# A change to a kernel

A Trainium2 kernel in Tile. Each change is traced through the code before it is run; then its result is given, and at the end why.

## The inputs

From the reference program:

~~~python
D_MODEL = 1024
BATCH = 1
SEQ = 1024
DEPTH = 2
CTX_LEN = 256
GRID_W = 64
Q_BLOCK = 128
ROPE_THETA = 10000.0
NORM_EPS = 1e-6
N_MIXERS = 2
GQA_HEADS = 16
GQA_KV_HEADS = 4
GQA_GROUP = GQA_HEADS // GQA_KV_HEADS
GQA_HEAD_DIM = 64
GQA_WIDTH = GQA_HEADS * GQA_HEAD_DIM
GQA_KV_WIDTH = GQA_KV_HEADS * GQA_HEAD_DIM
GQA_IN_COLS = 2 * GQA_KV_WIDTH + 2 * GQA_WIDTH
GQA_CTX_COLS = 2 * GQA_KV_WIDTH
MLA_HEADS = 16
MLA_NOPE = 64
MLA_ROPE = 32
MLA_V = 64
MLA_Q_LORA = 384
MLA_KV_LORA = 256
MLA_WIDTH = MLA_HEADS * MLA_V
MLA_CTX_COLS = MLA_KV_LORA + MLA_ROPE
MLA_IN_COLS = MLA_CTX_COLS + MLA_Q_LORA + MLA_WIDTH
kernel_name = "hybrid_gqa_mla_diffusion_block"
_drawn_inputs = setup_inputs
def setup_inputs(seed: int = 0) -> dict:
    key = jax.random.key(seed)
    ks = jax.random.split(key, 24)
    D = D_MODEL
    return {
        "x": _normal(ks[0], (BATCH, SEQ, D), 1.0),
        "c": _normal(ks[1], (BATCH, D), 1.0),
        "ctx": _normal(ks[2], (BATCH, CTX_LEN, D), 1.0),
        "c_ctx": _normal(ks[3], (D,), 1.0),
        "l0_w_mod": _normal(ks[4], (D, 3 * D), 0.5 * D ** -0.5),
        "l0_b_mod": _normal(ks[5], (3 * D,), 0.01),
        "l0_norm": _gain(ks[6], D),
        "l0_w_in": _normal(ks[7], (D, GQA_IN_COLS), D ** -0.5),
        "l0_q_norm": _gain(ks[8], GQA_HEAD_DIM),
        "l0_k_norm": _gain(ks[9], GQA_HEAD_DIM),
        "l0_w_out": _normal(ks[10], (GQA_WIDTH, D), GQA_WIDTH ** -0.5),
        "l1_w_mod": _normal(ks[11], (D, 3 * D), 0.5 * D ** -0.5),
        "l1_b_mod": _normal(ks[12], (3 * D,), 0.01),
        "l1_norm": _gain(ks[13], D),
        "l1_w_in": _normal(ks[14], (D, MLA_IN_COLS), D ** -0.5),
        "l1_kv_a_norm": _gain(ks[15], MLA_KV_LORA),
        "l1_w_kv_b": _normal(ks[16], (MLA_KV_LORA, MLA_HEADS * (MLA_NOPE + MLA_V)), MLA_KV_LORA ** -0.5),
        "l1_q_a_norm": _gain(ks[17], MLA_Q_LORA),
        "l1_w_q_b": _normal(ks[18], (MLA_Q_LORA, MLA_HEADS * (MLA_NOPE + MLA_ROPE)), MLA_Q_LORA ** -0.5),
        "l1_q_norm": _gain(ks[19], MLA_NOPE + MLA_ROPE),
        "l1_k_nope_norm": _gain(ks[20], MLA_NOPE),
        "l1_k_rope_norm": _gain(ks[21], MLA_ROPE),
        "l1_w_out": _normal(ks[22], (MLA_WIDTH, D), MLA_WIDTH ** -0.5),
    }
def setup_inputs(seed=0):
    import zlib
    import numpy as np
    out = dict(_drawn_inputs(seed))
    spreads = {}
    factors = {'ctx': 8.0,
     'c_ctx': 3.369,
     'l0_b_mod': 8.0,
     'l0_norm': 8.0,
     'l0_q_norm': 8.0,
     'l0_k_norm': 8.0,
     'l1_b_mod': 8.0,
     'l1_norm': 8.0,
     'l1_kv_a_norm': 8.0,
     'l1_q_a_norm': 8.0,
     'l1_w_q_b': 4.025,
     'l1_q_norm': 8.0,
     'l1_k_nope_norm': 8.0,
     'l1_k_rope_norm': 21.726}
    for name, (base, spread) in spreads.items():
        noise = np.random.default_rng([zlib.crc32(name.encode()), seed]).standard_normal(out[name].shape)
        drawn = base * np.exp(spread * noise) if base else spread * noise
        out[name] = __import__('jax').numpy.asarray(drawn.astype(out[name].dtype))
    for name, factor in factors.items():
        out[name] = (out[name] * factor).astype(out[name].dtype)
    return out
~~~

## The kernel

This version passes the check below. Parts that the changes do not touch are left out, as marked.

~~~python
from contextlib import ExitStack
import numpy as np
import concourse.bass as bass
import concourse.tile as tile
from concourse import mybir
from concourse.masks import make_identity
from concourse._compat import with_exitstack
F32 = mybir.dt.float32
F32R = mybir.dt.float32r
BF16 = mybir.dt.bfloat16
AF = mybir.ActivationFunctionType
ALU = mybir.AluOpType
AX = mybir.AxisListType
PSUM = bass.MemoryType.PSUM
DRAM = bass.MemoryType.DRAM
P = 128
D = 1024
KT = D // P
NL = 1024
NC = 256
NT = NL + NC
TL = NL // P
TT = NT // P
EPS = 1e-6
HALF = 512
def raw(ap):
    return ap.bitcast(F32)
@with_exitstack
def hybrid_kernel(ctx: ExitStack, tc: tile.TileContext, ins: dict, out: bass.AP, dbg=None):
    nc = tc.nc
    pe, act, dve, pool, sp = nc.tensor, nc.scalar, nc.vector, nc.gpsimd, nc.sync
    x_in = ins["x"][0]
    ctx_in = ins["ctx"][0]
# ... lines 34 to 40 stand in the diff
    pool.memset(mhalf, -0.5)
    x1d = dram.tile([NT, D], F32, name="x1d")
    gated = [dram.tile([2, D], F32, name=f"gated{i}") for i in range(2)]
    q0h = dram.tile([8, P, NT], F32, name="q0h")
    q0l = dram.tile([8, P, NT], F32, name="q0l")
    k0h = dram.tile([2, P, NT], F32, name="k0h")
# ... lines 47 to 56 left out
    sgd = [dram.tile([8, P, NT], F32, name="sgd0"), dram.tile([8, P, NL], F32, name="sgd1")]
    od = [dram.tile([8, P, NT], F32, name="od0"), dram.tile([8, P, NL], F32, name="od1")]
# ... lines 59 to 61 left out
    def mm3(ps, lh, ll, rh, rl, ks, first=True, last=True):
        ks = list(ks)
# ... lines 64 to 67 left out
    def staged(items, *stages):
        items = list(items)
        held = {}
        for t in range(len(items) + len(stages) - 1):
            for j, stage in enumerate(stages):
                i = t - j
                if 0 <= i < len(items):
                    held[i] = stage(items[i], held.get(i))
    def rstd_of(small, ss, n, tag):
        w = ss.shape[-1]
        ms = small.tile([P, w], F32, name=tag + "_ms", tag=tag + "_ms")
        dve.tensor_scalar(ms, ss, 1.0 / n, EPS, op0=ALU.mult, op1=ALU.add)
        rs = small.tile([P, w], F32, name=tag + "_rs", tag=tag + "_rs")
        pool.tensor_tensor(rs, ms, mhalf[:, :w], op=ALU.pow)
        return rs
    def ring_pair(dtype=F32R):
# ... lines 84 to 90 stand in the diff
        src = w[:, c0:c0 + cols].rearrange("(k p) n -> p k n", p=P)
        wid = min(cols, 1024)
        step = max(1, 1024 // cols)
        for k in range(0, kt, step):
            for c in range(0, cols, wid):
                n = min(step, kt - k)
                r = rawp.tile([P, 1024], F32, name="wraw", tag="wraw")
# ... lines 98 to 105 stand in the diff
    colsT = const.tile([P, 2, 32], F32, name="colsT")
# ... lines 107 to 145 stand in the diff
                sp.dma_start(brow[r:r + 1, :], ins[f"l{l}_b_mod"][2 * D:].rearrange("(o n) -> o n", o=1))
            pg = ps_mod.tile([4, 1024], F32, name="pg", tag="pm")[:2, :]
            for n in range(2):
                ns = slice(n * 512, (n + 1) * 512)
                pe.matmul(pg[:, ns], lhsT=fold, rhs=row[:, ns], start=True, stop=True)
# ... lines 151 to 153 left out
        t = ps_tp.tile([P, 512], F32, name="tp", tag="tp")
# ... lines 155 to 157 left out
        bias = colsT[:, l, 8 * sec:8 * sec + 8].unsqueeze(2).broadcast_to([P, KT, 2])
        if sec == 0:
            dve.tensor_tensor(Bv[l], tv, bias, op=ALU.add)
        else:
            nw = colsT[:, l, 24:32].unsqueeze(2).broadcast_to([P, KT, 2])
# ... lines 163 to 182 stand in the diff
        for k2 in range(KT // 2):
            t = ps_tp.tile([P, 512], F32, name="tp", tag="tp")
            for kk in range(2):
                for j in range(2):
                    k = 2 * k2 + kk
                    pe.transpose(t[:, kk * 256 + j * P: kk * 256 + (j + 1) * P], xs[j][:, k * P:(k + 1) * P], ident)
            h = tmpp.tile([P, 512], F32, name="hmod", tag="w512")
            for kk in range(2):
                k = 2 * k2 + kk
                dve.tensor_scalar(h[:, kk * 256:(kk + 1) * 256], t[:, kk * 256:(kk + 1) * 256],
                                  A[l][:, k, cond:cond + 1], Bv[l][:, k, cond:cond + 1], op0=ALU.mult, op1=ALU.add)
# ... lines 194 to 200 stand in the diff
        return (lambda k: hh[:, k, cs]), (lambda k: hl[:, k, cs])
    def alloc_hT(stl, stc, l):
        lat = stl.enter_context(tc.tile_pool(name=f"hlat{l}", bufs=1, reuse_waits="tile"))
        cxt = stc.enter_context(tc.tile_pool(name=f"hctx{l}", bufs=1, reuse_waits="tile"))
        return ((lat.tile([P, KT, NL], F32R, name="hh"), lat.tile([P, KT, NL], F32R, name="hl")),
                (cxt.tile([P, KT, NC], F32R, name="hhc"), cxt.tile([P, KT, NC], F32R, name="hlc")))
    def gate_slice(l, c, m, s0, n, w, hT, ps_mm, wk):
        hh, hl = hT[0 if s0 < NL else 1]
        hs = slice(s0 % NL, s0 % NL + n)
        ms = slice(m * P, (m + 1) * P)
        ps = ps_mm.tile([P, 512], F32, name="mm", tag="mm")
        mm3(ps[:, :n], lambda k: w[0][:, k, ms], lambda k: w[1][:, k, ms],
            lambda k: hh[:, k, hs], lambda k: hl[:, k, hs], range(KT))
        th = wk.tile([P, 512], F32, name="gth", tag="w512")
        act.activation(th[:, :n], ps[:, :n], AF.Tanh, scale=0.5)
        dve.scalar_tensor_tensor(th[:, :n], th[:, :n], 1.0, ps[:, :n], op0=ALU.add, op1=ALU.mult)
        sp.dma_start(sgd[l][4 * c + m, :, s0:s0 + n], th[:, :n])
    class Attention:
        def __init__(self, l, units, ops):
            self.l, self.units, self.ops = l, units, ops
            self.state = {}
            self.maxq, self.mainq = [], []
            for u in units:
                ms = [("lat", i) for i in range(8)] if u["kind"] == "lat" else []
                ms += [("ctx", 0), ("ctx", 1)]
# ... lines 226 to 247 stand in the diff
                vs = {}
                for kt in u["kts"]:
                    a = self.vp.tile([P, self.ops["vw"]], F32R, name="vh", tag="vh")
                    b = self.vp.tile([P, self.ops["vw"]], F32R, name="vl", tag="vl")
                    sp.dma_start(raw(a), vdh[self.l][u["vg"], kt])
# ... lines 253 to 297 left out
            ps = self.ps_s.tile([P, 1024], F32, name="st", tag="st")
# ... lines 299 to 310 left out
        def do_av(self, u, kt, ph, pl):
# ... lines 312 to 316 left out
            vh, vl = s["v"][kt]
            for src, v, f, e in ((ph, vh, True, False), (ph, vl, False, False), (pl, vh, False, True)):
                for n in range(2):
                    c0 = u["vcol"][n]
                    pe.matmul(s["av"][n], lhsT=v[:, c0:c0 + P], rhs=src[:, n * 512:(n + 1) * 512],
# ... lines 322 to 384 stand in the diff
            cond = 0 if tt < TL else 1
            if cond not in gb:
                gb[cond] = gp.tile([P, D], F32, name="gb", tag="gb")
                sp.dma_start(gb[cond], gated[l][cond:cond + 1, :].broadcast_to([P, D]))
            xt = xp.tile([P, D], F32, name="xt", tag="xt")
            sp.dma_start(xt, resid(tt))
            oh = op.tile([P, KT, P], F32R, name="oh", tag="oh")
            ol = op.tile([P, KT, P], F32R, name="ol", tag="ol")
            for ks in (slice(0, KT - 1), slice(KT - 1, KT)):
                sp.dma_start(raw(ol[:, ks, :]), od[l][ks, :, cs].rearrange("k p n -> p k n"))
                act.copy(oh[:, ks, :], raw(ol[:, ks, :]))
                dve.tensor_sub(ol[:, ks, :], raw(ol[:, ks, :]), raw(oh[:, ks, :]))
            ys = [ps_y.tile([P, 512], F32, name="y", tag="mm") for _ in range(2)]
            return oh, ol, xt, ys
        def mult(t, ks, first, last):
            oh, ol, xt, ys = t
            for n, (wh, wl) in enumerate(ws):
                mm3(ys[n], lambda k: oh[:, k, :], lambda k: ol[:, k, :],
                    lambda k: wh[:, k, :], lambda k: wl[:, k, :], ks, first, last)
        def add(tt, t):
            oh, ol, xt, ys = t
            cond = 0 if tt < TL else 1
            for n in range(2):
# ... lines 408 to 416 stand in the diff
            mult(ready[tt], range(KT - 1, KT), False, True)
            sink(tt, add(tt, ready[tt]))
        for tt in range(together, nt):
            t = load(tt)
            mult(t, range(KT), True, True)
            sink(tt, add(tt, t))
    w_in0 = ins["l0_w_in"]
    st0 = ExitStack()
    stP = ExitStack()
    ps_mm = stP.enter_context(tc.tile_pool(name="psmm0", bufs=3, space=PSUM, reuse_waits="tile"))
    stT = ExitStack()
    ps_tp = stT.enter_context(tc.tile_pool(name="pstp0", bufs=3, space=PSUM, reuse_waits="tile"))
    ps_mod = stT.enter_context(tc.tile_pool(name="psmod0", bufs=1, space=PSUM, reuse_waits="tile"))
    right = dict(side="right", reuse_waits="tile")
# ... lines 431 to 437 stand in the diff
    xs_all = {}
    def load_pair(pair):
        xs_all[pair] = []
        for j in range(2):
            tt = 2 * pair + j
            xt = xp.tile([P, D], F32, name="xt", tag="xt")
            src = x_in[tt * P:(tt + 1) * P, :] if tt < TL else ctx_in[(tt - TL) * P:(tt - TL + 1) * P, :]
            sp.dma_start(xt, src)
# ... lines 446 to 483 stand in the diff
        sq = wk.tile([P, 512], F32, name="sq", tag="w512")
        act.activation(sq[:, :n], ps, AF.Square)
        ss = small.tile([P, 8], F32, name="hss", tag="hss")
        dve.reduce_sum(ss[:, :nh], sq[:, :n].rearrange("p (h d) -> p h d", d=64), axis=AX.X)
        rs = rstd_of(small, ss[:, :nh], 64, f"h{nh}")
        pv = ps.rearrange("p (h d) -> p h d", d=64)
        t1 = wk.tile([P, 512], F32, name="t1", tag="w512")
        t1v = t1[:, :n].rearrange("p (h d) -> p h d", d=64)
        if tt < TL:
            dve.tensor_tensor(t1v, pv, cw[:, tt, :].unsqueeze(1).broadcast_to([P, nh, 64]), op=ALU.mult)
            t2 = wk.tile([P, 512], F32, name="t2", tag="w512")
            p5 = ps.rearrange("p (h a s d) -> p h a s d", a=2, s=2, d=16)
            o5 = t2[:, :n].rearrange("p (h a s d) -> p h a s d", a=2, s=2, d=16)
            sv = sw[:, tt, :].rearrange("p (a s d) -> p a s d", a=2, s=2)
            for s_ in range(2):
                dve.tensor_tensor(o5[:, :, :, s_, :], p5[:, :, :, 1 - s_, :],
                                  sv[:, :, s_, :].unsqueeze(1).broadcast_to([P, nh, 2, 16]), op=ALU.mult)
            pool.tensor_add(t1[:, :n], t1[:, :n], t2[:, :n])
        else:
            dve.tensor_tensor(t1v, pv, w.unsqueeze(1).broadcast_to([P, nh, 64]), op=ALU.mult)
        dve.tensor_tensor(t1v, t1v, rs.unsqueeze(2).broadcast_to([P, nh, 64]), op=ALU.mult)
        return t1
    def head_store(qn, nh, tt, dst_h, dst_l, pair0):
        tp = ps_tp.tile([P, 512], F32, name="tp", tag="tp")
        npair = nh // 2
        for j in range(npair):
            pe.transpose(tp[:, j * P:(j + 1) * P], qn[:, j * P:(j + 1) * P], ident)
        th = sg2.tile([P, 4, P], F32R, name="th", tag="th")
        tl = sg2.tile([P, 4, P], F32R, name="tl", tag="tl")
        split(th[:, :npair, :], tl[:, :npair, :], tp[:, :npair * P].rearrange("p (a n) -> p a n", n=P))
        cs = slice(tt * P, (tt + 1) * P)
        sp.dma_start(dst_h[pair0:pair0 + npair, :, cs].rearrange("a p n -> p a n"), raw(th[:, :npair, :]))
        sp.dma_start(dst_l[pair0:pair0 + npair, :, cs].rearrange("a p n -> p a n"), raw(tl[:, :npair, :]))
    def proj_tile(tt, w, cols):
        ps = ps_mm.tile([P, 512], F32, name="mm", tag="mm")
        lh, ll = h_cols(hT, tt)
        mm3(ps[:, :cols], lh, ll, lambda k: w[0][:, k, :], lambda k: w[1][:, k, :], range(KT))
        return ps
    vsth = tab.tile([P, 4, 3, 64], F32R, name="vsth")
# ... lines 523 to 529 stand in the diff
        ps = proj_tile(tt, wkv, 512)
        kn = head_norm(ps[:, :256], 4, tt, tabs["k"])
        split(vsth[:, :, 1, :], vstl[:, :, 1, :], ps[:, 256:512].rearrange("p (h d) -> p h d", d=64))
        sp.dma_start(vdh[0][:, tt].rearrange("g p n -> p g n"), raw(vsth).rearrange("p g a b -> p g (a b)"))
        sp.dma_start(vdl[0][:, tt].rearrange("g p n -> p g n"), raw(vstl).rearrange("p g a b -> p g (a b)"))
        if tt % 2 == 0 and tt + 2 < TT:
# ... lines 536 to 556 stand in the diff
        r = slice(64 * (g % 2), 64 * (g % 2) + 64)
        lat = u["kind"] == "lat"
        if at.kcache.get("g") != g:
            KA = kp.tile([P, NT], F32R, name="KA", tag="KA")
            KB = kp.tile([65, NT], F32R, name="KB", tag="KB")
            ks = slice(0 if lat else NL, NT)
# ... lines 563 to 585 left out
        return dict(KA=KA, KB=KB, QA=QA, QB=QB, mq=QA, mk=KA, crow=QB[64:65, :])
    def l0_scores(s, kt):
        ks = slice(kt * P, (kt + 1) * P)
# ... lines 589 to 597 left out
    for g in (3, 0, 1, 2):
        units.append(dict(kind="ctx", g=g, vg=g, vcol=(64, 0), kts=[8, 9]))
    def gate_path(l, c, w, hT, nt, ps_mm, wk):
        for m in range(4):
            for s0 in range(0, nt, 512):
# ... lines 603 to 626 stand in the diff
        gp = st.enter_context(tc.tile_pool(name="gp0", bufs=1, **right))
# ... lines 628 to 637 stand in the diff
                sp.dma_start(x1d[tt * P:(tt + 1) * P, :], xt)
            norm_rows(xt, small)
            xs_of.setdefault(tt // 2, []).append(xt)
            if tt % 2 == 0:
# ... lines 642 to 651 stand in the diff
        mm3(ps[:, :cols], lh, ll, lambda k: w[0][:, k, :], lambda k: w[1][:, k, :], range(KT))
        return ps
    def bcast(tab, name, n):
        t = tab.tile([P, n], F32, name="bc_" + name)
        sp.dma_start(t, ins[name].rearrange("(o d) -> o d", o=1).broadcast_to([P, n]))
# ... lines 657 to 664 left out
        tab = st.enter_context(tc.tile_pool(name="tab1a", bufs=1, **right))
        wk = st.enter_context(tc.tile_pool(name="wk1b", bufs=6, **right))
        sg2 = st.enter_context(tc.tile_pool(name="stg1a", bufs=2, **right))
        latp = st.enter_context(tc.tile_pool(name="latp1a", bufs=3, **right))
        small = st.enter_context(tc.tile_pool(name="sml1b", bufs=3, **right))
# ... lines 670 to 709 left out
            tp = ps_tp.tile([P, 512], F32, name="tp", tag="tp")
# ... lines 711 to 751 left out
                tp = ps_tp.tile([P, 512], F32, name="tp", tag="tp")
                for j in range(4):
                    pe.transpose(tp[:, j * P:(j + 1) * P], kn[:, j * P:(j + 1) * P], ident)
                th = sg2.tile([P, 4, P], F32R, name="th", tag="th")
# ... lines 756 to 778 left out
        return dict(KH=KH, KL=KL, QH=QH, QL=QL, mq=QH[0:96, :], mk=KH[0:96, :], crow=QH[96:97, :])
    def l1_scores(s, kt):
        ks = slice(kt * P, (kt + 1) * P)
# ... lines 782 to 785 left out
    for p_ in range(8):
        ps_ = {}
        for par in range(2):
            h = 2 * p_ + par
            units.append(dict(kind="lat", h=h, pair=p_, pairst=ps_, par=par, vg=h // 4,
                              vcol=(192 * (h % 4 // 2) + 64 * par,) * 2, kts=list(range(TT))))
# ... lines 792 to 800 stand in the diff
        latp = st.enter_context(tc.tile_pool(name="latp1b", bufs=3, **right))
        small = st.enter_context(tc.tile_pool(name="sml1c", bufs=3, **right))
        w_qa = bcast(tab, "l1_q_a_norm", 384)
        w_q = bcast(tab, "l1_q_norm", 96)
        cosB, sinB = rope_tables(tab)
# ... lines 806 to 827 left out
            tp = ps_tp.tile([P, 512], F32, name="tp", tag="tp")
# ... lines 829 to 836 left out
        def q_expand(item, _):
# ... lines 838 to 844 left out
            for q4 in range(2):
# ... lines 846 to 857 left out
                dve.tensor_tensor(t1v, pv, cwq[:, tt, :].unsqueeze(1).broadcast_to([P, 4, 96]), op=ALU.mult)
                t2 = small.tile([P, 4, 2, 2, 8], F32, name="qt2", tag="qt2")
                p5 = pv[:, :, 64:96].rearrange("p h (a s d) -> p h a s d", a=2, s=2)
                sv = swq[:, tt, :].rearrange("p (a s d) -> p a s d", a=2, s=2)
                for s_ in range(2):
# ... lines 863 to 869 stand in the diff
            w, c, tt = item
            cs = slice(tt * P, (tt + 1) * P)
            for q4 in range(2):
                h0 = 8 * c + 4 * q4
                tp = ps_tp.tile([P, 512], F32, name="tp", tag="tp")
                for j in range(4):
                    pe.transpose(tp[:96, j * P:(j + 1) * P], held[q4][:, j * 96:(j + 1) * 96], ident)
                th = sg2.tile([P, 4, P], F32R, name="th", tag="th")
                tl = sg2.tile([P, 4, P], F32R, name="tl", tag="tl")
                split(th[:96], tl[:96], tp[:96, :].rearrange("p (a n) -> p a n", n=P))
                sp.dma_start(q1h[h0:h0 + 4, :, cs].rearrange("a p n -> p a n"), raw(th[:96]))
                sp.dma_start(q1l[h0:h0 + 4, :, cs].rearrange("a p n -> p a n"), raw(tl[:96]))
# ... lines 882 to 917 stand in the diff
def _rope(rot_dim):
    f = np.float32
    row = np.repeat(np.arange(NL // 64, dtype=f), 64)
    col = np.tile(np.arange(64, dtype=f), NL // 64)
    axis = rot_dim // 2
# ... lines 923 to 943 left out
~~~

## The check

Each version is built for the chip and then run in the instruction-level simulator with its race detector on. The run must end, and the outputs must be finite and agree with the reference within bounds. A version can fail by a data race, a semaphore race, a deadlock, NaN or inf, wrong values, a read of memory that it has not written, or a refusal by the build. The simulator fills memory that was never written with NaN and refuses most reads of bytes that still belong to an earlier tile. Tile gives a tile its slot at its first write; tiles of one tag take their slots in the order in which the code first writes them, while other ready work may be reordered; a deadlock over slots is found when the kernel is built.

## Change 1, to the kernel above

~~~diff
--- before.py
+++ after.py
@@ -34,7 +34,8 @@
     const = ctx.enter_context(tc.tile_pool(name="const", bufs=1))
     dram = ctx.enter_context(tc.tile_pool(name="dram", bufs=1, space=DRAM))
     ring = ctx.enter_context(tc.tile_pool(name="ring", bufs=2))
-    rawp = ctx.enter_context(tc.tile_pool(name="raw", bufs=2))
+    rawp = ctx.enter_context(tc.tile_pool(name="raw", bufs=3))
+    sm_pool = ctx.enter_context(tc.tile_pool(name="sm", bufs=3))
     ident = const.tile([P, P], F32, name="ident")
     make_identity(nc, ident)
     mhalf = const.tile([P, 8], F32, name="mhalf")
@@ -84,7 +85,12 @@
         a = ring.tile([P, 4096], dtype, name="wa", tag="wa")
         b = ring.tile([P, 4096], dtype, name="wb", tag="wb")
         return a, b
-    def load_weight(w, kt, c0, cols):
+    lo_turn = [0]
+    def sub_any(lo, a, b, share):
+        lo_turn[0] += 1
+        eng = dve if share and lo_turn[0] % share == 0 else pool
+        eng.tensor_sub(lo, a, b)
+    def load_weight(w, kt, c0, cols, share=2):
         a, b = ring_pair()
         wh = a[:, : kt * cols].rearrange("p (k n) -> p k n", n=cols)
         wl = b[:, : kt * cols].rearrange("p (k n) -> p k n", n=cols)
@@ -98,8 +104,9 @@
                 rv = r[:, : n * wid].rearrange("p (k n) -> p k n", n=wid)
                 ks, cs = slice(k, k + n), slice(c, c + wid)
                 sp.dma_start(rv, src[:, ks, cs])
-                act.copy(wh[:, ks, cs], rv)
-                pool.tensor_sub(wl[:, ks, cs], rv, raw(wh[:, ks, cs]))
+                for j in range(n):
+                    act.copy(wh[:, k + j, cs], rv[:, j, :])
+                    sub_any(wl[:, k + j, cs], rv[:, j, :], raw(wh[:, k + j, cs]), share)
         return wh, wl
     s4 = const.tile([P, KT, 4], F32R, name="s4")
     fold = const.tile([4, 2], F32, name="fold")
@@ -107,39 +114,49 @@
     A = [const.tile([P, KT, 2], F32, name=f"A{i}") for i in range(2)]
     Bv = [const.tile([P, KT, 2], F32, name=f"B{i}") for i in range(2)]
     def cond_setup(sb, ps):
-        rows = sb.tile([P, 1024], F32, name="condrows", tag="xt")[:80, :P]
-        sp.dma_start(rows[64:72, :], ins["c"][0].rearrange("(a p) -> a p", p=P))
-        sp.dma_start(rows[72:80, :], ins["c_ctx"].rearrange("(a p) -> a p", p=P))
-        for l in range(2):
-            sp.dma_start(rows[32 * l:32 * l + 24, :], ins[f"l{l}_b_mod"].rearrange("(a p) -> a p", p=P))
-            sp.dma_start(rows[32 * l + 24:32 * l + 32, :], ins[f"l{l}_norm"].rearrange("(a p) -> a p", p=P))
+        rows = sb.tile([P, 1024], F32, name="condrows", tag="xt")[:16, :P]
+        sp.dma_start(rows[0:8, :], ins["c"][0].rearrange("(a p) -> a p", p=P))
+        sp.dma_start(rows[8:16, :], ins["c_ctx"].rearrange("(a p) -> a p", p=P))
         dve.tensor_add(fold, ident[0:4, 0:2], ident[0:4, 2:4])
-        t = ps.tile([P, 512], F32, name="tp", tag="tp")
-        pe.transpose(t[:, :80], rows, ident[:80, :80])
-        dve.tensor_copy(colsT, t[:, :64].rearrange("p (l j) -> p l j", l=2))
+        t = ps.tile([P, 512], F32, name="tp", tag="tp")[:, :16]
+        pe.transpose(t, rows, ident[:16, :16])
         th = const.tile([P, 16], F32, name="condth")
-        act.activation(th, t[:, 64:80], AF.Tanh, scale=0.5)
+        act.activation(th, t, AF.Tanh, scale=0.5)
         u = const.tile([P, 16], F32, name="condu")
-        dve.scalar_tensor_tensor(u, th, 1.0, t[:, 64:80], op0=ALU.add, op1=ALU.mult)
+        dve.scalar_tensor_tensor(u, th, 1.0, t, op0=ALU.add, op1=ALU.mult)
         dve.tensor_scalar(u, u, 0.5, None, op0=ALU.mult)
         uv = u.rearrange("p (j k) -> p k j", k=KT)
         dve.tensor_copy(s4[:, :, 0:2], uv)
         dve.tensor_sub(s4[:, :, 2:4], uv, raw(s4[:, :, 0:2]))
-    def mod_section(l, sec, tiles, sb, ps_mod, ps_tp, lo_eng):
+    def cols_setup(sb, ps):
+        rows = sb.tile([P, 1024], F32, name="colrows", tag="xt")[:64, :P]
+        for l in range(2):
+            sp.dma_start(rows[32 * l:32 * l + 24, :], ins[f"l{l}_b_mod"].rearrange("(a p) -> a p", p=P))
+            sp.dma_start(rows[32 * l + 24:32 * l + 32, :], ins[f"l{l}_norm"].rearrange("(a p) -> a p", p=P))
+        t = ps.tile([P, 512], F32, name="tp", tag="tp")[:, :64]
+        pe.transpose(t, rows, ident[:64, :64])
+        dve.tensor_copy(colsT, t.rearrange("p (l j) -> p l j", l=2))
+    def mod_section(l, sec, tiles, sb, ps_mod, ps_tp, share):
         pm = ps_mod.tile([4, 1024], F32, name="pm", tag="pm")
         w = ins[f"l{l}_w_mod"]
         for k in range(KT):
-            r, hi, lo = tiles(k)
-            sp.dma_start(r, w[k * P:(k + 1) * P, sec * D:(sec + 1) * D])
-            act.copy(hi, r)
-            lo_eng.tensor_sub(lo, r, raw(hi))
-            for src in (hi, lo):
-                for n in range(2):
-                    ns = slice(n * 512, (n + 1) * 512)
-                    pe.matmul(pm[:, ns], lhsT=s4[:, k, :], rhs=src[:, ns],
-                              start=(k == 0 and src is hi), stop=(k == KT - 1 and src is lo))
+            c0 = 0
+            while c0 < D:
+                r, hi, lo = tiles()
+                wid = r.shape[1]
+                sp.dma_start(r, w[k * P:(k + 1) * P, sec * D + c0:sec * D + c0 + wid])
+                act.copy(hi, r)
+                sub_any(lo, r, raw(hi), share)
+                for src in (hi, lo):
+                    for n in range(0, wid, 512):
+                        pe.matmul(pm[:, c0 + n:c0 + n + 512], lhsT=s4[:, k, :], rhs=src[:, n:n + 512],
+                                  start=(k == 0 and src is hi), stop=(k == KT - 1 and src is lo))
+                c0 += wid
+                yield
         row = sb.tile([P, 1024], F32, name="modrow", tag="xt")[:4, :]
-        act.copy(row, pm)
+        for n in range(2):
+            ns = slice(n * 512, (n + 1) * 512)
+            (act.copy if n else dve.tensor_copy)(row[:, ns], pm[:, ns])
         if sec == 2:
             brow = sb.tile([P, 1024], F32, name="modbrow", tag="xt")[:2, :]
             for r in range(2):
@@ -163,20 +180,20 @@
             s1 = const.tile([P, KT, 2], F32, name="mods1", tag="mods1")
             dve.tensor_tensor(s1, tv, bias, op=ALU.add)
             dve.scalar_tensor_tensor(A[l], s1, 1.0, nw, op0=ALU.add, op1=ALU.mult)
-    def mod_in_ring(l, sec, sb, ps_mod, ps_tp):
-        a, b = ring_pair()
-        def tiles(k):
-            r = rawp.tile([P, 1024], F32, name="wraw", tag="wraw")
-            ns = slice((k % 4) * 1024, (k % 4 + 1) * 1024)
-            return r, a[:, ns], b[:, ns]
-        mod_section(l, sec, tiles, sb, ps_mod, ps_tp, pool)
+    def mod_sections(which, *args):
+        for l, sec in which:
+            yield from mod_section(l, sec, *args)
+            yield
+    def drain(gen):
+        for _ in gen:
+            pass
     def norm_rows(xt, small):
         junk = small.tile([P, D], BF16, name="junk", tag="junk", bufs=1)
         ss = small.tile([P, 1], F32, name="xss", tag="xss")
         act.activation(junk, xt, AF.Square, accum_out=ss)
         rs = rstd_of(small, ss, D, "x")
         dve.tensor_scalar(xt, xt, rs, None, op0=ALU.mult)
-    def modulate(l, pair, xs, hT, ps_tp, tmpp):
+    def modulate(l, pair, xs, hT, ps_tp, tmpp, share=2):
         cond = 1 if pair == 4 else 0
         hh, hl = hT[cond]
         cs = slice(0, 256) if cond else slice(pair * 256, pair * 256 + 256)
@@ -194,7 +211,7 @@
             hv = h.rearrange("p (k n) -> p k n", k=2)
             hi = hh[:, 2 * k2:2 * k2 + 2, cs]
             act.copy(hi, hv)
-            pool.tensor_sub(hl[:, 2 * k2:2 * k2 + 2, cs], hv, raw(hi))
+            sub_any(hl[:, 2 * k2:2 * k2 + 2, cs], hv, raw(hi), share)
     def h_cols(hT, tt):
         hh, hl = hT[0 if tt < TL else 1]
         cs = slice((tt % TL) * P, (tt % TL + 1) * P)
@@ -226,22 +243,24 @@
                 self.maxq += [(u, m, i == 0, i == len(ms) - 1) for i, m in enumerate(ms)]
                 self.mainq += [(u, kt) for kt in u["kts"]]
             self.mi = 0
+            self.step = 0
+            self.deferred = []
             self.vcache = {}
             self.kcache = {}
+            self.sm = sm_pool
         def open_early(self, st):
             l = self.l
             self.kp = st.enter_context(tc.tile_pool(name=f"kp{l}", bufs=2, side="right", reuse_waits="tile"))
             self.qp = st.enter_context(tc.tile_pool(name=f"qp{l}", bufs=self.ops["qbufs"], side="right", reuse_waits="tile"))
-            self.sm = st.enter_context(tc.tile_pool(name=f"sm{l}", bufs=3, side="right", reuse_waits="tile"))
             self.ps_m = st.enter_context(tc.tile_pool(name=f"psm{l}", bufs=1, space=PSUM, side="right", reuse_waits="tile"))
-        def open_late(self, st):
+        def open_late(self, st, stp):
             l = self.l
-            self.vp = st.enter_context(tc.tile_pool(name=f"vp{l}", bufs=self.ops["vbufs"], reuse_waits="tile"))
-            self.pp = st.enter_context(tc.tile_pool(name=f"pp{l}", bufs=3, reuse_waits="tile"))
             self.op = st.enter_context(tc.tile_pool(name=f"op{l}", bufs=2, reuse_waits="tile"))
+            self.vp = stp.enter_context(tc.tile_pool(name=f"vp{l}", bufs=self.ops["vbufs"], reuse_waits="tile"))
+            self.pp = stp.enter_context(tc.tile_pool(name=f"pp{l}", bufs=3, reuse_waits="tile"))
             self.rd = st.enter_context(tc.tile_pool(name=f"rd{l}", bufs=4, space=DRAM))
-            self.ps_s = st.enter_context(tc.tile_pool(name=f"pss{l}", bufs=2, space=PSUM, reuse_waits="tile"))
-            self.ps_o = st.enter_context(tc.tile_pool(name=f"pso{l}", bufs=2, space=PSUM, reuse_waits="tile"))
+            self.ps_s = stp.enter_context(tc.tile_pool(name=f"pss{l}", bufs=2, space=PSUM, reuse_waits="tile"))
+            self.ps_o = stp.enter_context(tc.tile_pool(name=f"pso{l}", bufs=2, space=PSUM, reuse_waits="tile"))
         def load_v(self, u):
             key = (u["vg"], len(u["kts"]))
             if key not in self.vcache:
@@ -322,63 +341,88 @@
                               start=first and f, stop=last and e)
             if last:
                 self.finish(u)
+        def later(self, *stages):
+            for gap, fn in stages:
+                self.deferred.append((self.step + gap, fn))
+        def run_deferred(self, upto):
+            due = sorted((d for d in self.deferred if d[0] <= upto), key=lambda d: d[0])
+            self.deferred = [d for d in self.deferred if d[0] > upto]
+            for d in due:
+                d[1]()
         def finish(self, u):
             l, op, sm = self.l, self.op, self.sm
-            s = self.state[id(u)]
-            o = op.tile([P, 1024], F32, name="os", tag="os", bufs=3)
+            s = self.state.pop(id(u))
+            lat = u["kind"] == "lat"
+            o = op.tile([P, 1024], F32, name="os", tag="os")
             for n in range(2):
                 act.copy(o[:, n * 512:(n + 1) * 512], s["av"][n])
             cs = sm.tile([P, 8], F32, name="cs", tag="cs")
-            cr = sm.tile([P, 8], F32, name="cr", tag="cr")
-            rrow = self.rd.tile([1, 1024], F32, name="rrow", tag="rrow")
-            if u["kind"] == "lat":
+            if lat:
                 par, ps_ = u["par"], u["pairst"]
                 sr = 64 if par == 0 else 0
+                sl = slice(0, 64) if par == 0 else slice(64, 128)
                 sp.dma_start(cs, o[sr:sr + 1, :])
-                dve.reciprocal(cr, cs)
-                sp.dma_start(rrow.rearrange("o (a b) -> (o a) b", a=P), cr)
                 if par == 0:
                     ps_["rb"] = op.tile([P, 1024], F32, name="rb", tag="rb")
                     ps_["sg"] = op.tile([P, 1024], F32, name="sg", tag="sg")
                     sp.dma_start(ps_["sg"], sgd[l][u["pair"], :, :NL])
                 rb, sg = ps_["rb"], ps_["sg"]
-                sl = slice(0, 64) if par == 0 else slice(64, 128)
-                sp.dma_start(rb[sl, :], rrow.broadcast_to([64, 1024]))
-                pool.tensor_mul(rb[sl, :], rb[sl, :], sg[sl, :])
-                pool.tensor_mul(o[sl, :], o[sl, :], rb[sl, :])
-                sp.dma_start(od[l][u["pair"], sl, :NL], o[sl, :])
             else:
+                g = u["g"]
                 sp.dma_start(cs[0:64, :], o[64:65, 0:512])
                 sp.dma_start(cs[64:128, :], o[0:1, 512:1024])
+                rb = op.tile([P, 1024], F32, name="rb", tag="rb")
+                sg = op.tile([P, 1024], F32, name="sg", tag="sg")
+                sp.dma_start(sg[:, :512].rearrange("p (a n) -> p a n", a=2),
+                             sgd[l][2 * g:2 * g + 2, :, NL:].rearrange("a p n -> p a n"))
+            rrow = self.rd.tile([1, 1024], F32, name="rrow", tag="rrow")
+            def invert():
+                cr = sm.tile([P, 8], F32, name="cr", tag="cr")
                 dve.reciprocal(cr, cs)
                 sp.dma_start(rrow.rearrange("o (a b) -> (o a) b", a=P), cr)
-                rb = op.tile([P, 1024], F32, name="rb", tag="rb")
-                sg = op.tile([P, 1024], F32, name="sg", tag="sg")
-                g = u["g"]
-                sp.dma_start(sg[:, :512].rearrange("p (a n) -> p a n", a=2),
-                             sgd[l][2 * g:2 * g + 2, :, NL:].rearrange("a p n -> p a n"))
-                for h in range(2):
-                    sl = slice(64 * h, 64 * h + 64)
-                    sp.dma_start(rb[sl, :512], rrow[:, h * 512:(h + 1) * 512].broadcast_to([64, 512]))
-                pool.tensor_mul(rb[:, :512], rb[:, :512], sg[:, :512])
-                for h in range(2):
-                    sl = slice(64 * h, 64 * h + 64)
-                    ov = o[sl, h * 512:(h + 1) * 512]
-                    pool.tensor_mul(ov, ov, rb[sl, :512])
-                    sp.dma_start(od[l][2 * g:2 * g + 2, sl, NL:].rearrange("a p n -> p a n"),
-                                 ov.rearrange("p (a n) -> p a n", a=2))
+            def spread():
+                if lat:
+                    sp.dma_start(rb[sl, :], rrow.broadcast_to([64, 1024]))
+                else:
+                    for h in range(2):
+                        sp.dma_start(rb[64 * h:64 * h + 64, :512],
+                                     rrow[:, h * 512:(h + 1) * 512].broadcast_to([64, 512]))
+            def scale():
+                if lat:
+                    pool.tensor_mul(rb[sl, :], rb[sl, :], sg[sl, :])
+                    pool.tensor_mul(o[sl, :], o[sl, :], rb[sl, :])
+                else:
+                    pool.tensor_mul(rb[:, :512], rb[:, :512], sg[:, :512])
+                    for h in range(2):
+                        hs = slice(64 * h, 64 * h + 64)
+                        ov = o[hs, h * 512:(h + 1) * 512]
+                        pool.tensor_mul(ov, ov, rb[hs, :512])
+            def store():
+                if lat:
+                    sp.dma_start(od[l][u["pair"], sl, :NL], o[sl, :])
+                else:
+                    for h in range(2):
+                        hs = slice(64 * h, 64 * h + 64)
+                        sp.dma_start(od[l][2 * g:2 * g + 2, hs, NL:].rearrange("a p n -> p a n"),
+                                     o[hs, h * 512:(h + 1) * 512].rearrange("p (a n) -> p a n", a=2))
+            self.later((1, invert), (2, spread), (3, scale), (5, store))
         def run(self, lead):
             prev = None
             for i, (u, kt) in enumerate(self.mainq):
+                self.step = i
                 if kt == u["kts"][0]:
                     self.load_v(u)
                 p = self.do_scores(u, kt)
                 self.advance(i + 1 + lead)
                 if prev is not None:
                     self.do_av(*prev)
+                self.run_deferred(i)
                 prev = (u, kt, *p)
+            self.step += 1
             self.do_av(*prev)
-    def out_proj(l, ws, resid, sink, nt, op, xp, gp, ps_y, together):
+        def flush(self):
+            self.run_deferred(1 << 30)
+    def out_proj(l, ws, resid, sink, nt, op, xp, gp, ps_y, together, started):
         gb = {}
         def load(tt):
             cs = slice(tt * P, (tt + 1) * P)
@@ -408,9 +452,10 @@
                 ns = slice(n * 512, (n + 1) * 512)
                 yt = op.tile([P, 512], F32, name="yt", tag="yt")
                 dve.tensor_mul(yt, ys[n], gb[cond][:, ns])
-                pool.tensor_add(xt[:, ns], xt[:, ns], yt)
+                (dve if n else pool).tensor_add(xt[:, ns], xt[:, ns], yt)
             return xt
         ready = [load(tt) for tt in range(together)]
+        started()
         for t in ready:
             mult(t, range(KT - 1), True, False)
         for tt in range(together):
@@ -431,7 +476,7 @@
     stR = ExitStack()
     tab = stR.enter_context(tc.tile_pool(name="tab0", bufs=1, **right))
     xp = stR.enter_context(tc.tile_pool(name="xp0", bufs=4, **right))
-    wk = stR.enter_context(tc.tile_pool(name="wk0", bufs=6, **right))
+    wk = stR.enter_context(tc.tile_pool(name="wk0", bufs=5, **right))
     sg2 = stR.enter_context(tc.tile_pool(name="stg0", bufs=2, **right))
     small = stR.enter_context(tc.tile_pool(name="sml0", bufs=3, **right))
     cond_setup(xp, ps_tp)
@@ -446,38 +491,39 @@
             norm_rows(xt, small)
             xs_all[pair].append(xt)
     with tc.tile_pool(name="modw", bufs=1, reuse_waits="tile") as mp:
-        def mod_tiles(k):
+        def mod_tiles():
             return (mp.tile([P, 1024], F32, name="mraw", tag="mraw", bufs=8),
                     mp.tile([P, 1024], F32R, name="mhi", tag="mhi", bufs=4),
                     mp.tile([P, 1024], F32R, name="mlo", tag="mlo", bufs=4))
-        mod_section(0, 0, mod_tiles, xp, ps_mod, ps_tp, dve)
-        mod_section(0, 1, mod_tiles, xp, ps_mod, ps_tp, dve)
+        gen = mod_section(0, 0, mod_tiles, xp, ps_mod, ps_tp, 1)
+        for _ in range(KT - 1):
+            next(gen)
+        cols_setup(xp, ps_tp)
+        drain(gen)
+        gen = mod_section(0, 1, mod_tiles, xp, ps_mod, ps_tp, 1)
+        for _ in range(4):
+            next(gen)
         load_pair(0)
+        drain(gen)
     hT = alloc_hT(st0, st0, 0)
     wkv = load_weight(w_in0, KT, 0, 512)
-    cosT = tab.tile([P, TL, 64], F32, name="cosT")
-    sinT = tab.tile([P, TL, 64], F32, name="sinT")
-    sp.dma_start(cosT, ins["rope_cos0"].rearrange("(t p) d -> p t d", p=P))
-    sp.dma_start(sinT, ins["rope_sin0"].rearrange("(t p) d -> p t d", p=P))
-    tabs = {}
-    for nm in ("k", "q"):
-        w = tab.tile([P, 64], F32, name=f"w_{nm}")
+    modulate(0, 0, xs_all[0], hT, ps_tp, wk, 1)
+    def rope_gain(nm, tp_):
+        cw = tp_.tile([P, TL, 64], F32, name=f"cw_{nm}")
+        sw = tp_.tile([P, TL, 64], F32, name=f"sw_{nm}")
+        w = tp_.tile([P, 64], F32, name=f"w_{nm}")
+        sp.dma_start(cw, ins["rope_cos0"].rearrange("(t p) d -> p t d", p=P))
+        sp.dma_start(sw, ins["rope_sin0"].rearrange("(t p) d -> p t d", p=P))
         sp.dma_start(w, ins[f"l0_{nm}_norm"].rearrange("(o d) -> o d", o=1).broadcast_to([P, 64]))
-        if nm == "q":
-            cw, sw = cosT, sinT
-        else:
-            cw = tab.tile([P, TL, 64], F32, name=f"cw_{nm}")
-            sw = tab.tile([P, TL, 64], F32, name=f"sw_{nm}")
-        tabs[nm] = (cw, sw, w)
-    for nm in ("k", "q"):
-        cw, sw, w = tabs[nm]
-        pool.tensor_mul(cw, cosT, w.unsqueeze(1).broadcast_to([P, TL, 64]))
+        pool.tensor_mul(cw, cw, w.unsqueeze(1).broadcast_to([P, TL, 64]))
         for h in range(2):
             for s_ in range(2):
                 o_ = h * 32 + s_ * 16
                 i_ = h * 32 + (1 - s_) * 16
-                pool.tensor_mul(sw[:, :, o_:o_ + 16], sinT[:, :, o_:o_ + 16],
+                pool.tensor_mul(sw[:, :, o_:o_ + 16], sw[:, :, o_:o_ + 16],
                                 w[:, i_:i_ + 16].unsqueeze(1).broadcast_to([P, TL, 16]))
+        return cw, sw, w
+    tabs = {"k": rope_gain("k", tab)}
     def head_norm(ps, nh, tt, tabset):
         cw, sw, w = tabset
         n = nh * 64
@@ -523,7 +569,6 @@
     vstl = tab.tile([P, 4, 3, 64], F32R, name="vstl")
     pool.memset(raw(vsth), 2.0)
     pool.memset(raw(vstl), 0.0)
-    modulate(0, 0, xs_all[0], hT, ps_tp, wk)
     def kv_stage(tt, _):
         if tt % 2 == 0 and tt + 2 < TT:
             load_pair(tt // 2 + 1)
@@ -536,21 +581,35 @@
             modulate(0, tt // 2 + 1, xs_all[tt // 2 + 1], hT, ps_tp, wk)
         return kn
     staged(range(TT), kv_stage, lambda tt, kn: head_store(kn, 4, tt, k0h, k0l, 0))
+    wq0 = load_weight(w_in0, KT, 512, 512)
+    stR.close()
+    stR = ExitStack()
+    tabs["q"] = rope_gain("q", stR.enter_context(tc.tile_pool(name="tabq0", bufs=1, **right)))
+    wk = stR.enter_context(tc.tile_pool(name="wk0q", bufs=7, **right))
+    sg2 = stR.enter_context(tc.tile_pool(name="stg0q", bufs=2, **right))
+    small = stR.enter_context(tc.tile_pool(name="sml0q", bufs=3, **right))
+    mp = stR.enter_context(tc.tile_pool(name="modw2", bufs=2, **right))
+    xp = stR.enter_context(tc.tile_pool(name="modx", bufs=2, **right))
+    def mod_tiles2():
+        return (mp.tile([P, 512], F32, name="mraw", tag="mraw"),
+                mp.tile([P, 512], F32R, name="mhi", tag="mhi"),
+                mp.tile([P, 512], F32R, name="mlo", tag="mlo"))
+    mods = mod_sections(((0, 2), (1, 0), (1, 1), (1, 2)), mod_tiles2, xp, ps_mod, ps_tp, 2)
     def q_chunk(c, w):
-        staged(range(TT), lambda tt, _: head_norm(proj_tile(tt, w, 512), 8, tt, tabs["q"]),
-               lambda tt, qn: head_store(qn, 8, tt, q0h, q0l, 4 * c))
-    wq0 = load_weight(w_in0, KT, 512, 512)
-    mod_in_ring(0, 2, xp, ps_mod, ps_tp)
+        def first(tt, _):
+            r = head_norm(proj_tile(tt, w, 512), 8, tt, tabs["q"])
+            for _ in range(4):
+                next(mods, None)
+            return r
+        staged(range(TT), first, lambda tt, qn: head_store(qn, 8, tt, q0h, q0l, 4 * c))
     q_chunk(0, wq0)
     wq1 = load_weight(w_in0, KT, 1024, 512)
-    mod_in_ring(1, 0, xp, ps_mod, ps_tp)
     q_chunk(1, wq1)
+    drain(mods)
     wg0 = load_weight(w_in0, KT, 1536, 512)
-    mod_in_ring(1, 1, xp, ps_mod, ps_tp)
-    wg1 = load_weight(w_in0, KT, 2048, 512)
-    mod_in_ring(1, 2, xp, ps_mod, ps_tp)
     stR.close()
     stT.close()
+    wg1 = load_weight(w_in0, KT, 2048, 512)
     def l0_load(u, at):
         qp, kp = at.qp, at.kp
         g = u["g"]
@@ -603,24 +662,26 @@
                 gate_slice(l, c, m, s0, min(512, nt - s0), w, hT, ps_mm, wk)
     at = Attention(0, units, dict(scale=0.125, load=l0_load, scores=l0_scores, qbufs=3, vbufs=13, vw=192))
     stE = ExitStack()
+    with tc.tile_pool(name="wkg0a", bufs=4, **right) as wkg:
+        gate_path(0, 0, wg0, hT, NT, ps_mm, wkg)
     at.open_early(stE)
-    with tc.tile_pool(name="wkg0", bufs=4, **right) as wkg:
-        gate_path(0, 0, wg0, hT, NT, ps_mm, wkg)
+    with tc.tile_pool(name="wkg0b", bufs=2, **right) as wkg:
         at.advance(12)
         gate_path(0, 1, wg1, hT, NT, ps_mm, wkg)
     stP.close()
     st0.close()
-    wo = [load_weight(ins["l0_w_out"], KT, 512 * n, 512) for n in range(2)]
-    with ExitStack() as stL:
-        at.open_late(stL)
-        at.run(12)
+    wo = [load_weight(ins["l0_w_out"], KT, 512 * n, 512, 0) for n in range(2)]
+    stL, stLP = ExitStack(), ExitStack()
+    at.open_late(stL, stLP)
+    at.run(12)
+    stLP.close()
     stE.close()
     w_in1 = ins["l1_w_in"]
     stl, stc, stP = ExitStack(), ExitStack(), ExitStack()
-    hT = alloc_hT(stl, stc, 1)
-    ps_mm = stP.enter_context(tc.tile_pool(name="psmm1", bufs=4, space=PSUM, reuse_waits="tile"))
     stT = ExitStack()
-    ps_tp = stT.enter_context(tc.tile_pool(name="pstp1", bufs=4, space=PSUM, reuse_waits="tile"))
+    rpsum = dict(space=PSUM, reuse_waits="tile")
+    ps_mm = stP.enter_context(tc.tile_pool(name="psmm1", bufs=4, **rpsum))
+    ps_tp = stT.enter_context(tc.tile_pool(name="pstp1", bufs=4, **rpsum))
     with ExitStack() as st:
         op = st.enter_context(tc.tile_pool(name="opp0", bufs=2, **right))
         xp = st.enter_context(tc.tile_pool(name="xpp0", bufs=4, **right))
@@ -628,10 +689,11 @@
         wk = st.enter_context(tc.tile_pool(name="wk1a", bufs=3, **right))
         small = st.enter_context(tc.tile_pool(name="sml1a", bufs=3, **right))
         hold = []
+        hT1 = []
         def flush(upto):
             while len(hold) >= upto and hold:
                 pair, xs = hold.pop(0)
-                modulate(1, pair, xs, hT, ps_tp, wk)
+                modulate(1, pair, xs, hT1[0], ps_tp, wk)
         xs_of = {}
         def sink0(tt, xt):
             if tt < TL:
@@ -642,10 +704,15 @@
                 flush(1)
             else:
                 hold.append((tt // 2, xs_of[tt // 2]))
+        def started0():
+            at.flush()
+            stL.close()
+            hT1.append(alloc_hT(stl, stc, 1))
         def resid0(tt):
             return x_in[tt * P:(tt + 1) * P, :] if tt < TL else ctx_in[(tt - TL) * P:(tt - TL + 1) * P, :]
-        out_proj(0, wo, resid0, sink0, TT, op, xp, gp, ps_mm, 1)
+        out_proj(0, wo, resid0, sink0, TT, op, xp, gp, ps_mm, 1, started0)
         flush(1)
+    hT = hT1[0]
     def proj1(tt, w, cols):
         ps = ps_mm.tile([P, 512], F32, name="mm", tag="mm")
         lh, ll = h_cols(hT, tt)
@@ -792,9 +859,6 @@
     at = Attention(1, units, dict(scale=float(96 ** -0.5), load=l1_load, scores=l1_scores, qbufs=2, vbufs=12, vw=384))
     stE = ExitStack()
     with ExitStack() as st:
-        KQ_EARLY = True
-        stE.enter_context(ExitStack())
-        at.open_sb = None
         tab = st.enter_context(tc.tile_pool(name="tab1b", bufs=1, **right))
         wk = st.enter_context(tc.tile_pool(name="wk1c", bufs=6, **right))
         sg2 = st.enter_context(tc.tile_pool(name="stg1b", bufs=2, **right))
@@ -863,7 +927,7 @@
                     dve.tensor_tensor(t2[:, :, :, s_, :], p5[:, :, :, 1 - s_, :],
                                       sv[:, :, s_, :].unsqueeze(1).broadcast_to([P, 4, 2, 8]), op=ALU.mult)
                 pool.tensor_add(t1v[:, :, 64:96], t1v[:, :, 64:96], t2.rearrange("p h a s d -> p h (a s d)"))
-                pool.tensor_tensor(t1v, t1v, rs.unsqueeze(2).broadcast_to([P, 4, 96]), op=ALU.mult)
+                dve.tensor_tensor(t1v, t1v, rs.unsqueeze(2).broadcast_to([P, 4, 96]), op=ALU.mult)
                 held.append(t1)
             return held
         def q_store(item, held):
@@ -882,36 +946,43 @@
         wqb = load_weight(ins["l1_w_q_b"], 3, 0, 768)
         wg = load_weight(w_in1, KT, 672, 512)
         slices = [(m, s0) for m in range(4) for s0 in (0, 512)]
-        def gate_step(item, _=None):
-            tt = item[2]
-            m, s0 = slices[tt]
-            gate_slice(1, 0, m, s0, 512, wg, hT, ps_mm, wk)
-            return _
-        staged([(wqb, 0, tt) for tt in range(TL)], q_expand, gate_step, q_store)
+        def gate_step(c, w, n):
+            def step(item, held):
+                if item[2] < n:
+                    m, s0 = slices[item[2]]
+                    gate_slice(1, c, m, s0, 512, w, hT, ps_mm, wk)
+                return held
+            return step
+        staged([(wqb, 0, tt) for tt in range(TL)], q_expand, gate_step(0, wg, 8), q_store)
         wqb1 = load_weight(ins["l1_w_q_b"], 3, 768, 768)
         wg1 = load_weight(w_in1, KT, 1184, 512)
-        staged([(wqb1, 1, tt) for tt in range(TL)], q_expand, q_store)
+        staged([(wqb1, 1, tt) for tt in range(TL)], q_expand, gate_step(1, wg1, 4), q_store)
     stT.close()
     at.open_early(stE)
     with tc.tile_pool(name="wkg1", bufs=4, **right) as wkg:
         at.advance(6)
-        gate_path(1, 1, wg1, hT, NL, ps_mm, wkg)
+        for m, s0 in slices[4:]:
+            gate_slice(1, 1, m, s0, 512, wg1, hT, ps_mm, wkg)
         at.advance(11)
     stP.close()
     stl.close()
-    wo = [load_weight(ins["l1_w_out"], KT, 512 * n, 512) for n in range(2)]
-    with ExitStack() as stL:
-        at.open_late(stL)
-        at.run(11)
+    wo = [load_weight(ins["l1_w_out"], KT, 512 * n, 512, 0) for n in range(2)]
+    stL, stLP = ExitStack(), ExitStack()
+    at.open_late(stL, stLP)
+    at.run(11)
+    stLP.close()
     stE.close()
     with ExitStack() as st:
         op = st.enter_context(tc.tile_pool(name="opp1", bufs=3, **right))
         xp = st.enter_context(tc.tile_pool(name="xpp1", bufs=3, **right))
         gp = st.enter_context(tc.tile_pool(name="gp1", bufs=1, **right))
-        ps_y = st.enter_context(tc.tile_pool(name="psy1", bufs=6, space=PSUM, reuse_waits="tile"))
+        ps_y = st.enter_context(tc.tile_pool(name="psy1", bufs=6, **rpsum))
         def sink1(tt, xt):
             sp.dma_start(out[0, tt * P:(tt + 1) * P, :], xt)
-        out_proj(1, wo, lambda tt: x1d[tt * P:(tt + 1) * P, :], sink1, TL, op, xp, gp, ps_y, 3)
+        def started1():
+            at.flush()
+            stL.close()
+        out_proj(1, wo, lambda tt: x1d[tt * P:(tt + 1) * P, :], sink1, TL, op, xp, gp, ps_y, 3, started1)
 _INS = ["x", "c", "ctx", "c_ctx", "l0_w_mod", "l0_b_mod", "l0_norm", "l0_w_in", "l0_q_norm", "l0_k_norm", "l0_w_out",
         "l1_w_mod", "l1_b_mod", "l1_norm", "l1_w_in", "l1_kv_a_norm", "l1_w_kv_b", "l1_q_a_norm", "l1_w_q_b",
         "l1_q_norm", "l1_k_nope_norm", "l1_k_rope_norm", "l1_w_out"]
~~~

### Trace

1. Hunks, in order.
   - `rawp` goes from 2 to 3 slots, and `sm_pool` becomes global.
   - `sub_any` alternates the low-part subtraction between VectorE and GpSimd, and `load_weight` splits by row.
   - `cond_setup` and `cols_setup` are separated.
   - `mod_section` becomes a generator over pieces of `wid`.
   - `mod_in_ring` is replaced by `mod_sections`. `modulate` gains `share`.
   - `Attention` defers the parts of `finish`, `os` drops from 3 to 2 slots, and `open_late` uses two stacks.
   - `out_proj` calls `started` after the first loads.
   - Layer 0 tables, pools and gate order move. `alloc_hT` for layer 1 moves into `started0`.
   - Layer 1 gate steps are interleaved. `started1` flushes after three loads.

2. `load_weight`: for cols=512, `step`=2 and `wid`=512, so n=2 and j=0,1 writes `wh[:, k+j, cs]` from `rv[:, j, :]`. For cols=768, `step`=1 and n=1. Every row is written once. With share=0, `share and ...` is falsy, so GpSimd is chosen with no modulo by zero. All operands are SBUF, so either engine is legal.

3. Set-up: `cond_setup` writes rows 0..15 and transposes with `ident[:16, :16]`. Column j of `t` is row j, so 0..7 is `c` and 8..15 is `c_ctx`, matching `(j k)`. `colsT` is first needed at the tail of section (0,0). Seven `next` calls process k=0..6, `cols_setup` writes `colsT`, and `drain` does k=7 and the tail. The write therefore precedes the read.

4. Does splitting a section upset PSUM accumulation? `pm` is [4,1024] fp32, two banks. With `wid`=512, c0=0 goes to bank 0 and c0=512 to bank 1. Each bank gets start only at k=0 on `hi` and stop at k=7 on `lo`. The skill page on PSUM says a first matmul clears its whole 2 KiB bank; each bank holds only one group here, so interleaved projections in `ps_mm` do not disturb it. Banks: 3 + 3 + 2 = 8.

5. Are all sections finished? Each has 16 yields plus one, so four make 68. Two chunks of ten tiles with four `next` calls give 80, and `drain(mods)` follows before `stR.close()`. `row` and `brow` fit two `xt` slots; lines 151 to 153 are left out. `gated[0]` is written well before layer 0's `out_proj`.

6. Rope tables: `cw` and `sw` are loaded by DMA, then multiplied in place with identical input and output slices. The gain comes from `i_`, the other half, as before. `modulate(0, 0, ...)` now comes before the tables but after `alloc_hT`; its inputs exist.

7. Attention slots. Unit A of a ctx run finishes at step s, B at s+2, C at s+4, while A's `store` is traced at s+5. `os` has two slots, so C's first copy waits for a store that stands later in the code. Does a cycle close? A's store needs A's `scale` (s+3), `spread` (s+2) and `invert` (s+1), none of which needs C. Ready work may be reordered, so the store can go ahead. `sg` for C is written at s+4, after A's scale at s+3; `rb` is first written in `spread`, later still; `cs` has three slots and is read one step on. No cycle is shown.

8. Space is tightest in layer 0's output projection after `alloc_hT`. Ring 65536, raw 12288, hidden tiles 81920, `opp0` 16384+4096, `xpp0` 16384, `gp0` 4096, `wk1a` 6144, junk 2048: 208896 bytes. The usable space is about 208 KiB, leaving about 3,900. Printed const tiles come to about 1.4 KiB, `sm_pool`'s `cs` and `cr` 192 bytes, and the small statistics about 0.3 KiB padded. That leaves roughly 2 KiB; any tags of `sm` or `const` in left-out lines are not countable.

9. Pool stacks: `stL` holds `op` beneath `vp` and `pp` in `stLP`. `stLP` closes first, `stL` closes in `started`, and only then does `alloc_hT` open on the left. The flush uses `op` and `rd` before `stL.close()`, and `sm` is global. Lifetimes hold.

10. Deferred stores against `load`, layer 0. Let N be `len(mainq)`. The four ctx units fill the last 8 entries, so the last unit before them finishes at i=N-8 and its store runs at N-3, inside the loop. `together` is 1: `load(0)` reads columns 0..127 of `od[0]`, written only by lat stores. The ctx columns are read at tt=8 and 9, after `at.flush()`. This ordering is sound, taking the left-out append lines to hold the lat units.

11. The same for layer 1. Units are appended for `p_` 0..7 and `par` 0,1, all lat, ten key tiles each: N=160. Unit 14 finishes at i=150 and stores at 155. Unit 15 finishes after the loop: `self.step += 1` makes the step 160, then `self.do_av(*prev)` calls `finish`, which queues `invert` 161, `spread` 162, `scale` 163 and `store` 165. `run` makes no further `run_deferred` call, so only `flush` can issue them.

12. Who calls `flush`? `started1`, called in `out_proj` after `ready = [load(tt) for tt in range(together)]` with together=3. Each `load` performs `sp.dma_start(raw(ol[:, ks, :]), od[l][ks, :, cs]...)` for `slice(0, 7)` and for `slice(7, 8)`. The second reads `od[1][7, 0:128, cs]` at tt=0,1,2. Partitions 64..127 of pair 7 are written only by `od[l][u["pair"], sl, :NL]` of unit 15, whose store is traced after these reads. Tile tracks dependencies in traced order, so the store waits for the reads, not the reverse. Those 64×384 elements are unwritten DRAM on every schedule.

13. Consequence: the memory is NaN-filled. `act.copy` and `dve.tensor_sub` carry NaN into `oh` and `ol` at k=7, and `mult(t, range(7, 8), ...)` contracts over all partitions, so rows 0..383 of `out` would be NaN.

14. Remaining places: `gate_step(1, wg1, 4)` does slices 0..3 and the loop does `slices[4:]`, eight in all, and `held` passes through to `q_store`. VectorE replaces GpSimd on an SBUF multiply, which is legal.

15. Weighing: the early read in step 12 is certain; slot pressure and space (steps 7, 8) are only possible. The build is forecast to succeed, and the run to meet never-written `od[1]` bytes. The simulator fills such bytes with NaN, so the failure is expected to appear as NaN, with an unwritten-read report as the near alternative.

Verdict before the run: it produces NaN or inf (chance of passing: 4 in 100).

### Result

The version produced NaN or inf.

~~~text
NonfiniteError: od1_97 has 8192 nan elements, 50%
~~~

## Trying a fix

Step 12 found this fault. The message's 8192 elements are 64 partitions by 128 columns, half of the 128 by 128 slice that one `load` reads at k=7 from `od[1]`. That read alone must follow `started()`, which keeps the other prefetches ahead of the flush.

~~~diff
--- before.py
+++ after.py
@@ -426,5 +426,4 @@
         gb = {}
         def load(tt):
-            cs = slice(tt * P, (tt + 1) * P)
             cond = 0 if tt < TL else 1
             if cond not in gb:
@@ -435,10 +434,14 @@
             oh = op.tile([P, KT, P], F32R, name="oh", tag="oh")
             ol = op.tile([P, KT, P], F32R, name="ol", tag="ol")
-            for ks in (slice(0, KT - 1), slice(KT - 1, KT)):
-                sp.dma_start(raw(ol[:, ks, :]), od[l][ks, :, cs].rearrange("k p n -> p k n"))
-                act.copy(oh[:, ks, :], raw(ol[:, ks, :]))
-                dve.tensor_sub(ol[:, ks, :], raw(ol[:, ks, :]), raw(oh[:, ks, :]))
             ys = [ps_y.tile([P, 512], F32, name="y", tag="mm") for _ in range(2)]
-            return oh, ol, xt, ys
+            t = (oh, ol, xt, ys)
+            fetch(tt, t, slice(0, KT - 1))
+            return t
+        def fetch(tt, t, ks):
+            oh, ol, xt, ys = t
+            cs = slice(tt * P, (tt + 1) * P)
+            sp.dma_start(raw(ol[:, ks, :]), od[l][ks, :, cs].rearrange("k p n -> p k n"))
+            act.copy(oh[:, ks, :], raw(ol[:, ks, :]))
+            dve.tensor_sub(ol[:, ks, :], raw(ol[:, ks, :]), raw(oh[:, ks, :]))
         def mult(t, ks, first, last):
             oh, ol, xt, ys = t
@@ -457,6 +460,7 @@
         ready = [load(tt) for tt in range(together)]
         started()
-        for t in ready:
+        for tt, t in enumerate(ready):
             mult(t, range(KT - 1), True, False)
+            fetch(tt, t, slice(KT - 1, KT))
         for tt in range(together):
             mult(ready[tt], range(KT - 1, KT), False, True)
@@ -464,4 +468,5 @@
         for tt in range(together, nt):
             t = load(tt)
+            fetch(tt, t, slice(KT - 1, KT))
             mult(t, range(KT), True, True)
             sink(tt, add(tt, t))
~~~

Unit 15's store is now traced by `started()` before any read of `od[1]` at k=7, so Tile makes those reads wait for it. The early reads cover pairs 0 to 6, stored inside `run`. Tile counts, slots and pools are unchanged, and each k is still fetched once before its product. What remains is a value error or a race at the end of layer 1, which the NaN may have hidden; that is judged a small risk. Chance of passing: 88 in 100.

The patched version passed the check.

The run confirms the cause: with the k=7 reads traced after `started()` the version passes, and no second fault shows; the patched version was not run on a chip. The patch cures the fault and keeps the deferral and the early fetches of k 0 to 6. It gives up the early k=7 fetch for the first `together` tiles, in layer 0 too, where step 10 finds that fetch sound.

## Why change 1 failed

A dependency follows traced order, so a read traced first cannot wait for a later store; this comes from step 12's account of Tile, and the check's NaN fill made it visible. A chip would be harmed too, since the store is ordered after the read and whatever HBM held goes into the last rows of the contraction (not run). The kernel before the change has the same early `load`, but its `finish` traced the `od` store immediately, inside `run`.

The trace in hindsight. The forecast before the first run was right. Step 12 decided it, with step 11 giving the step numbers, which recount correctly. The failing run settles the build doubts of steps 7 and 8 for that version: the program was built. It did not reach the NaN rows of `out` in step 13. Step 10 rests on left-out append lines for the lat units of layer 0, step 8 on left-out `sm` tags and, where it calls that place the tightest, on tile sizes in left-out lines, and step 5 on the left-out lines 151 to 153 inside the section tail.

To carry over. When stores are put in a deferred queue, check that every read that needs their bytes, prefetches included, is traced after the call that issues the store. For the stores still queued when the loop ends, that call is the flush.
